# A change to a kernel

A Trainium2 kernel in raw Bass. Each change is traced through the code before it is run; then its result is given, and at the end why.

## The inputs

From the reference program:

~~~python
D_MODEL = 1024
BATCH = 1
SEQ = 256
DEPTH = 2
N_MIXERS = 2
PLE_DIM = 256
FFN_HIDDEN = ((8 * D_MODEL // 3 + 255) // 256) * 256
DA_HEADS = 8
DA_HEAD_DIM = D_MODEL // (2 * DA_HEADS)
Q_BLOCK = 128
NA_HEADS = 16
NA_HEAD_DIM = D_MODEL // NA_HEADS
GRID_W = 64
NA_KR = 8
NA_KC = 16
NORM_EPS = 1e-6
SUBLN_EPS = 1e-5
N_HEADS = 16
HEAD_DIM = D_MODEL // N_HEADS
HD = N_HEADS * HEAD_DIM
D_FF = ((8 * D_MODEL + 3 * 256 - 1) // (3 * 256)) * 256
BLOCK_Q = 128
N_A = DEPTH // 2
N_B = DEPTH - N_A
EPS = 1e-6
_drawn_inputs = setup_inputs
def setup_inputs(seed=0):
    out = dict(first_inputs(seed))
    for name, value in second_inputs(seed + 1).items():
        if name != "x":
            out[name + "_2"] = value
    return out
def setup_inputs(seed=0):
    import zlib
    import numpy as np
    out = dict(_drawn_inputs(seed))
    spreads = {}
    factors = {'norm_ple': 5.791,
     'da_lambda_k1': 8.0,
     'da_lambda_q2': 8.0,
     'na_b_qkv': 3.836,
     'attn_norm_g_2': 2.789,
     'shared_norm_g_2': 3.397,
     'shared_b_f_2': 5.372,
     'shared_k_norm_g_2': 8.0,
     'fox_q_norm_g_2': 8.0,
     'ple_norm_g_2': 8.0}
    for name, (base, spread) in spreads.items():
        noise = np.random.default_rng([zlib.crc32(name.encode()), seed]).standard_normal(out[name].shape)
        drawn = base * np.exp(spread * noise) if base else spread * noise
        out[name] = __import__('jax').numpy.asarray(drawn.astype(out[name].dtype))
    for name, factor in factors.items():
        out[name] = (out[name] * factor).astype(out[name].dtype)
    return out
~~~

## The kernel

This version passes the check below. Parts that the changes do not touch are left out, as marked.

~~~python
from contextlib import ExitStack
import math
import concourse.bass as bass
from concourse import mybir
F32 = mybir.dt.float32
F32R = mybir.dt.float32r
U16 = mybir.dt.uint16
BF16 = mybir.dt.bfloat16
ALU = mybir.AluOpType
ACT = mybir.ActivationFunctionType
AX_X = mybir.AxisListType.X
P = 128
S = 256
T = S // P
D = 1024
KB = D // P
F = 2816
GC_COLS = 256
NG = F // GC_COLS
PD = 256
HG = 4
L_DA, L_NA, L_SB, L_FX = range(4)
LAYERS = 4
SCALE = 0.125
# ... lines 25 to 29 left out
RING = 6
AHEAD = RING - 2
# ... lines 32 to 39 left out
def landed(u):
    return 32 * (u // RING + (u % RING > 1))
LO_AHEAD = AHEAD - 1
U_QKV = 0
QK_UNITS, V_UNITS = KB // 2, KB // 4
GROUP_UNITS = QK_UNITS + V_UNITS
U_WO = U_QKV + HG * GROUP_UNITS
SIDE_SLOT = U_WO + 6
GAIN_SLOT = 14
U_GU0 = U_WO + KB
U_FFN = U_GU0 + 4
U_DOWN_LAST = U_FFN + 6 * (NG - 1)
U_PROJ = U_DOWN_LAST + 2
U_GATE = U_PROJ + 2
UNITS = U_GATE + KB
G_WO, G_DOWN, G_GATE, GROUPS = 4, 5, 6, 7
def outs(b, L, g):
    if b < 2:
        return GROUPS * L + g
    return (GROUPS - HG // 2) * L + (g // 2 if g < G_WO else g - HG // 2)
def count(labels):
# ... lines 61 to 88 stand in the diff
    return [["turnp1", "pv0", "pv1" + place], ["turno" + place], [], [], [], []]
def steps(tables, L, s, place="front"):
    found = []
    for j in (range(HG) if L == L_FX and s == GROUP_UNITS + QK_UNITS else range(HG)[::-1]):
        r = s - GROUP_UNITS * j - QK_UNITS
        if L == L_FX and j == 0 and r > 0:
            r = r if r == 1 else r - 1 if r > 2 else -1
        if 0 <= r < len(tables[L]) + 3:
            names = tables[L][r] if r < len(tables[L]) else []
            if L == L_DA and j == HG - 1 and r >= LAST_PV:
                names = last_steps(tables)[r - LAST_PV]
            if j % 2 == 0 or (L == L_FX or joined(L)) and j < HG - 1:
                names = [x for x in names if x.rstrip("+*") not in V_WAITS[L]]
                names = names + [x + "+" for x in V_WAITS[L] if V_WAITS[L][x] == r]
# ... lines 103 to 107 left out
def keys(L, t):
    return P if L >= L_SB and t == 0 else S
def split_scores(L):
    return L < L_SB
def p_blocks(L, t):
    n = keys(L, t) // P
    if L == L_DA:
        return [(0, b, k) for b in range(2) for k in range(n)]
    return [(q, b, k) for q in range(2) for b in range(2) for k in range(n)]
def all_steps(L, s):
    return [x for place in ("front", "middle", "behind") for x in steps(PE_STEPS, L, s, place)]
def across(L, j):
    return L < L_FX and j > 0
def by_dma(L, j):
    return L in (L_NA, L_SB,) and j < HG - 1
P_TURN = count([(L, j, t) for L in range(LAYERS) for j in range(HG) for t in range(T) if by_dma(L, j)])
DVE_LEAD = 9
RS_SLOT = 6
ACROSS = count([(L, j, b) for L in range(LAYERS) for j in range(HG) for b in range(2)
                if across(L, j) and split_scores(L)])
def tiles_of(name):
    return [int(name[-1])] if name[-1] in "01" else range(T)
FORGET = {2: "flog", 3: "flogB", 5: "flogT", 6: "fcum"}
def halves_at(r):
    return (2 * r, 2 * r + 1)
def turn_events():
    ev = []
    for L in range(LAYERS):
        for s in range(UNITS):
            for n, first in enumerate((0, U_GU0, U_GATE - 1)):
                if s in (first, first + 1) and (L, n) != (0, 0):
                    ev += [("x", L, n, q) for q in halves_at(s - first)]
            if L == L_FX and s in FORGET:
                ev.append((FORGET[s], L))
            if L < L_FX and s == RS_SLOT:
                ev.append(("rs", L))
            for name, j in all_steps(L, s):
                if name.startswith("turnqk") and not across(L, j):
                    ev += [("qk", L, j, t) for t in tiles_of(name)]
                elif name == "scores1" and joined(L):
                    ev += [("s", L, j, q) for q in range(2)]
                elif name.startswith("turnp") and not by_dma(L, j):
                    t = int(name[-1])
                    ev += [("p", L, j, t, n) for n in range(len(p_blocks(L, t)) // 4)]
                elif name in ("pv0", "pv1"):
                    ev.append(("pv", L, j, int(name[-1])))
                elif name in ("turno", "pvt"):
# ... lines 155 to 161 left out
EV = {x: n for n, x in enumerate(EV_LIST)}
# ... lines 163 to 166 left out
ATT = count([(L, j, t) for L in range(LAYERS) for j in range(HG) for t in range(1 if joined(L) else T)])
SOFT = count([(L, j, t) for L in (L_DA, L_NA, L_FX) for j in range(HG) for t in range(T)])
# ... lines 169 to 172 left out
def unit_parts(L, s):
    if s < U_WO:
        b = s % GROUP_UNITS
        kv_gain = GAIN_SHARED if L == L_FX else GAIN_MIX[L]
        if b >= QK_UNITS:
            at = kv_gain + V_UNITS * 2 * (s // GROUP_UNITS % 2) + 2 * (b - QK_UNITS)
            return [(512 * k, 512 * k + 512, at + k) for k in range(2)]
        if L == L_FX:
# ... lines 181 to 183 left out
    if s < U_GU0:
        return [(0, 1024, GAIN_SUB if L == L_DA else None)]
    if s < U_DOWN_LAST:
        b = s - U_GU0 if s < U_FFN else (s - U_FFN) % 6
# ... lines 188 to 193 left out
def build(nc, a, out):
    ctx = ExitStack()
    with ctx:
# ... lines 197 to 202 left out
        raw = sb("raw", [P, RING, 1024])
        whi = sb("whi", [P, RING, 1024], F32R)
        wlo = sb("wlo", [P, RING, 1024], F32R)
# ... lines 206 to 221 left out
        bias = sb("bias", [P, T, HG, 1024])
# ... lines 223 to 264 left out
        dist = nab[:, :, 0:S]
# ... lines 266 to 268 left out
        rpb_dram = nc.dram_tensor("rpb_scratch", (120, 2, RPB_ROW), F32, kind="Internal").ap()
        nfc_dram = nc.dram_tensor("nfc_scratch", (16, S), F32, kind="Internal").ap()
        acc = [ps(f"acc{b}", [P, 512]) for b in range(4)]
        sc = ps("sc", [P, 2, 512])
        tb = [ps(f"turn{b}", [P, 512]) for b in range(2)]
        weights_in = [sem(f"weights_in{i}") for i in range(RING)]
# ... lines 275 to 283 left out
        p_planes, p_turned, p_joined = sem("p_planes"), [sem(f"p_turned{t}") for t in range(T)], sem("p_joined")
# ... lines 285 to 289 left out
        turn_out = [sem(f"turn_out{b}") for b in range(2)]
# ... lines 291 to 312 left out
        def acc_wait(eng, L, g, b, last):
            jobs = HG + HG // 2
            if g < HG:
                done, own = g + (g + b // 2) // 2 + 1, b % 2 == 0
            else:
                done, own = jobs + 3 * (g - HG) + b + 1, b < 3
            if own:
                eng.wait_ge(acc_done, (jobs + 3 * (GROUPS - HG)) * L + done)
            else:
                eng.wait_ge(unit_done, UNITS * L + last + 1)
        def wait_out(eng, e):
            eng.wait_ge(turn_out[e % 2], e // 2 + 1)
# ... lines 325 to 353 left out
        def _(sp):
            def load(u, parts, turns=0):
                if not isinstance(turns, int) or u >= RING:
                    sp.wait_ge(lo_done, turns * 6 + splits(u - RING))
                for dst, src, n in parts:
                    sp.dma_start(dst, src).then_inc(weights_in[u % RING], 16 * n)
# ... lines 360 to 380 left out
            def gu_parts(L, u, b, c0):
                gate, up, at = gate_up(L)
                dst = raw[:, u % RING, :].rearrange("p (k s c) -> p s k c", k=2, s=2)
                parts = []
                for sx, (w, off) in enumerate(((gate, 0), (up, at))):
                    src = w[2 * b * P:(2 * b + 2) * P, bass.ds(c0 + off, GC_COLS)]
                    parts.append((dst[:, sx], src.rearrange("(k p) c -> p k c", p=P), 1))
                return parts
            def turn_p(L, s):
                for name, j in steps(DVE_STEPS, L, s):
                    if name.startswith("planes" if L == L_NA else "post") and by_dma(L, j):
                        t = int(name[-1])
                        n = P_TURN[(L, j, t)]
                        sp.wait_ge(p_planes, n)
                        if n > T:
                            sp.wait_ge(p_joined, n - T)
                        sp.dma_start_transpose(p_target(L, t).rearrange("p (b s) -> p b s", s=P), p_source(L, j, t))\
                            .then_inc(p_turned[t], 16)
            for L in range(LAYERS):
                base = UNITS * L
                v_w = v_cols[L]
                for s in range(U_QKV, U_WO):
                    u, j, b = base + s, s // GROUP_UNITS, s % GROUP_UNITS
                    turn_p(L, s - DVE_LEAD)
                    if u < len(X_PARTS):
                        load_x(u)
                    if L == 0 and u > RING:
                        load_misc(u - RING - 1)
# ... lines 409 to 412 left out
                    elif b < QK_UNITS:
                        load(u, [(raw[:, u % RING, :], a["qk"][L, j, b], 2)])
                    else:
                        w, at = v_w
                        kb, c = 2 * (b - QK_UNITS) + V_UNITS * 2 * (j % 2), at + j // 2 * 512
                        load(u, [(raw[:, u % RING, :].rearrange("p (k c) -> p k c", k=2),
                                  w[kb * P:(kb + 2) * P, c:c + 512].rearrange("(k p) c -> p k c", p=P), 2)])
                    if u in ROWS_BEHIND:
                        t = ROWS_BEHIND[u]
                        sp.dma_start(h[:, t, :], a["x"][0, t * P:(t + 1) * P, :]).then_inc(x_in[t], 16)
                for kb in range(KB):
                    u = base + U_WO + kb
                    turn_p(L, U_WO + kb - DVE_LEAD)
                    load(u, [(raw[:, u % RING, :], rows(wo_w[L], kb, 0, D), 2)])
                for b in range(4):
                    u = base + U_GU0 + b
                    load(u, gu_parts(L, u, b, 0))
                def turn_planes():
                    for t in range(T):
                        sp.dma_start_transpose(planes_t.rearrange("p h k s -> p (h k) s")[:, :, t * P:(t + 1) * P],
                                               planes[:, t].rearrange("p h c -> p (h c)")).then_inc(planes_turned, 16)
                def ffn_body(i, turned):
                    for b in range(4):
                        u = base + U_FFN + b
                        load(u, gu_parts(L, u, b, i * GC_COLS + GC_COLS), i)
                        if b == turned:
                            turn_planes()
                    for b in range(2):
                        u = base + U_FFN + 4 + b
                        src = down_w[L].rearrange("(g k p) c -> g k p c", k=2, p=P)[bass.ds(i, 1), b]
                        load(u, [(raw[:, u % RING, :], src.rearrange("g p c -> p (g c)"), 2)], i)
# ... lines 444 to 447 left out
                def proj_parts(u, half):
                    dst = raw[:, u % RING, :].rearrange("p (k c) -> p k c", k=2)
                    return [(dst, proj_w[L][:, half * 512:half * 512 + 512].rearrange("(k p) c -> p k c", p=P), 2)]
                for b in range(2):
                    u = base + U_DOWN_LAST + b
                    load(u, [(raw[:, u % RING, :], rows(down_w[L], 2 * (NG - 1) + b, 0, D), 2)])
# ... lines 454 to 457 left out
                for kb in range(KB):
                    u = base + U_GATE + kb
                    load(u, [(raw[:, u % RING, :], rows(pgate_w[L], kb, 0, D), 2)])
# ... lines 461 to 467 left out
        def _(pool):
# ... lines 469 to 477 left out
            for t in range(T):
                pool.iota(dist[:, t, :], pattern=[[-1, S]], base=t * P, channel_multiplier=1,
                          allow_small_or_imprecise_dtypes=True).then_inc(iota_ready, 1)
            pool.wait_ge(iota_ready, T)
            for t in range(T):
                back = bias[:, t, HG - 1, 0:S]
                link(pool.tensor_scalar(back, dist[:, t, :], 0.0, -2.0, ALU.max, ALU.mult))
                pool.tensor_tensor(dist[:, t, :], dist[:, t, :], back, ALU.add).then_inc(dist_ready, 1)
            def alibi(j):
                pool.wait_ge(dist_ready, T)
# ... lines 488 to 497 stand in the diff
                pool.tensor_tensor(dst, dst, powm[:, 0:n], ALU.pow).then_inc(ready, 1)
            def norm(L, n):
                i = NORM[(L, n)] - 1
                pool.wait_ge(ss_ready, 2 * (SUMS[(L, n)] + 1))
                if (L, n) == (2, 0):
                    for t in range(T):
                        link(pool.tensor_scalar(rstd[:, i, t:t + 1], ss[:, i, t:t + 1], 1.0 / D, v2[:, t:t + 1],
                                                ALU.mult, ALU.add))
                    pool.tensor_tensor(rstd[:, i, :], rstd[:, i, :], powm[:, 0:2], ALU.pow).then_inc(rstd_ready, 1)
                    return
                rms(rstd[:, i, :], ss[:, i, :], 2, D, EPS, rstd_ready)
                if (L, n) == (1, 3):
                    link(pool.tensor_scalar(v2[:, :], ss[:, i, :], EPS / D, EPS * EPS, ALU.mult, ALU.add))
# ... lines 511 to 514 left out
            def head_rms(j):
                if j == 0:
                    link(pool.tensor_scalar(eps_h[:, :], ss[:, NORM[(L_FX, 0)] - 1, :], EPS / D, EPS * EPS,
                                            ALU.mult, ALU.add))
                for t in range(T):
                    pool.wait_ge(sh_ready, 2 * j + t + 1)
                    link(pool.tensor_scalar(r_h[:, t, :], ss_h[:, t, :], 1.0 / 64, eps_h[:, t:t + 1], ALU.mult,
                                            ALU.add))
                    pool.tensor_tensor(r_h[:, t, :], r_h[:, t, :], powm[:, 0:8], ALU.pow).then_inc(rh_ready, 1)
            def forget_load(j):
                pool.dma_start(bias[:, 1, j, :], nfc_dram[4 * j:4 * j + 4, :].rearrange("h (a c) -> a (h c)", a=1)
                               .to_broadcast([P, 4 * S])).then_inc(nfc_load[j], 16)
            def load_nab(j):
                src = a["na_b_qkv"].rearrange("a (s c) -> a s c", s=3)[:, :, j * 256:j * 256 + 256]
                pool.dma_start(nab[:, j % 2, :].rearrange("p (s c) -> p s c", s=3),
                               src.to_broadcast([P, 3, 256])).then_inc(nab_in[j % 2], 16)
            def later_tables():
# ... lines 532 to 541 left out
                link(pool.tensor_scalar(rpb_back[:, :, 0:31], rpb_rows[:, :, ::-1], 1.0, 1.0 / SCALE, ALU.mult,
                                        ALU.mult))
# ... lines 544 to 551 left out
            def rpb_gather(t, r2, j):
                for par in range(2):
                    src = bass.AP(tensor=rpb_dram.tensor,
                                  offset=((4 * j + par) * 15 + 7 - 2 * t - r2) * RPB_ROW + 15 - 63,
                                  ap=[[1, 64], [2 * 15 * RPB_ROW, 2], [1, 256]])
                    dst = bias[64 * r2:64 * r2 + 64, t, j, par * 512:par * 512 + 512]
                    pool.dma_start(dst.rearrange("p (x c) -> p x c", x=2), src).then_inc(rpb_in, 16)
            def rpb_window(t, j):
                for par in range(2):
                    b = bias[:, t, j, par * 512:par * 512 + 512].rearrange("p (r c) -> p r c", c=64)
                    last = pool.tensor_tensor(b, b, window[:, ::-1].unsqueeze(1).to_broadcast([P, 8, 64]), ALU.add)
                return last
            alibi(0)
            for L in range(LAYERS):
                if L == L_NA:
# ... lines 567 to 571 left out
                if L == L_DA:
                    alibi(1)
                    alibi(2)
                if L == L_FX:
                    head_rms(0)
                    pool.wait_ge(nfc_store, 16)
                for s in range(U_GU0):
                    if L == L_NA and s < U_WO and s % GROUP_UNITS == 0:
# ... lines 580 to 583 left out
                    for name, j in all_steps(L, s):
                        if L == L_FX and name == "evacqk":
# ... lines 586 to 598 left out
                if L == L_DA:
                    pool.wait_ge(rpb_store, 16)
                    pool.wait_ge(z_ready, ATT[(L_DA, HG - 1, T - 1)])
                    pieces = [(t, j) for t in range(T) for j in range(HG)]
                    for n, (t, j) in enumerate(pieces):
# ... lines 604 to 607 left out
                        last = rpb_window(t, j)
                    last.then_inc(bias_ready, T)
# ... lines 610 to 613 left out
        def _(act):
# ... lines 615 to 621 left out
            def split(u, parts, turns=0):
                act.wait_ge(weights_in[u % RING], turns * 32 + landed(u))
                if not isinstance(turns, int) or u >= RING:
                    act.wait_ge(unit_done, turns * 6 + (u - RING + 1))
# ... lines 626 to 647 left out
            def turn_x(L, n, quarters):
                for q in quarters:
# ... lines 650 to 652 left out
                    act.activation(xhi[:, 4 * hf:4 * hf + 4, t * P:(t + 1) * P],
                                   tb[e % 2][:, :].rearrange("p (k c) -> p k c", k=4), ACT.Copy).then_inc(turn_hi, 1)
            def attention(L, name, j):
                t = int(name[-1]) if name[-1] in "01" else 0
                B = j % 2
                kk = keys(L, t)
                zt = z[:, t, :].rearrange("p (x c) -> p x c", c=S)[:, :, 0:kk]
# ... lines 660 to 678 left out
                elif name.startswith("turnqk") and across(L, j):
# ... lines 680 to 683 left out
                    for b in range(2):
                        act.wait_ge(bank_out[b], GROUPS * L + j + 1)
                        for c in range(2):
                            n, src = 2 * b + c, qkv[:, B, b, c * S:(c + 1) * S]
                            if L == L_NA:
                                ins = act.activation(qkT[:, n, :], src, ACT.Identity,
                                                     bias=qk_bias[:, 4 * j + n:4 * j + n + 1])
# ... lines 691 to 693 left out
                elif name.startswith("turnqk"):
                    if L == 2 and j == 0:
                        act.wait_ge(fin_ready, T)
                    for t in tiles_of(name):
                        e = EV[("qk", L, j, t)]
                        act.wait_ge(turned, e + 1)
                        src = tb[e % 2][:, :].rearrange("p (k c) -> p k c", k=4)
                        dst = qkT[:, :, t * P:(t + 1) * P]
                        if split_scores(L):
                            act.activation(dst, src, ACT.Copy).then_inc(turn_hi, 1)
# ... lines 704 to 711 left out
                        ins.then_inc(turn_out[e % 2], 1)
                elif name.startswith("exp"):
                    if L == L_SB:
                        scores_wait(act, L, j, t)
                        if j and by_dma(L, j - 1):
                            act.wait_ge(p_joined, P_TURN[(L, j - 1, t)])
                        tmp = aT[:, t, :].rearrange("p (x c) -> p x c", c=S)[:, :, 0:kk]
                        act.activation(tmp, zt, ACT.Sigmoid, scale=-1.0)
                        act.activation(zt, zt, ACT.Sigmoid).then_inc(sp_ready, 1)
# ... lines 721 to 740 left out
                elif name.startswith("turnp"):
# ... lines 742 to 745 left out
                    if j and by_dma(L, j - 1):
                        act.wait_ge(p_joined, P_TURN[(L, j - 1, t)])
                    dst = aT[:, t, 0:512]
                    if kk == P:
                        dst = aT[:, t, :].rearrange("p (x k c) -> p x k c", k=2, c=P)[:, :, 0, :]
                        act.activation(dst, tb[e % 2][:, :].rearrange("p (x c) -> p x c", c=P), ACT.Copy)\
                            .then_inc(turn_out[e % 2], 1)
                    else:
                        act.activation(dst, tb[e % 2][:, :], ACT.Copy).then_inc(turn_out[e % 2], 1)
# ... lines 755 to 782 left out
            for L in range(LAYERS):
                base = UNITS * L
                for s in range(U_FFN):
# ... lines 786 to 825 left out
                    if L == L_FX and s == 3:
# ... lines 827 to 829 left out
                        act.activation(f2[:, :, :], f2[:, :, :], ACT.Ln, bias=1.0).then_inc(f_sp, 1)
# ... lines 831 to 837 left out
                act.wait_ge(unit_done, base + U_GU0 + 4)
# ... lines 839 to 874 left out
                ffn_body(NG - 2, last=True)
                for s in range(U_DOWN_LAST, UNITS):
                    if s in (U_PROJ + 1, U_GATE):
                        hf = s - U_PROJ - 1
                        for t in range(T):
# ... lines 880 to 883 left out
                            act.activation(z[:, t, hf * 512:hf * 512 + 512], sc[:, t, :], ACT.Copy)\
# ... lines 885 to 899 left out
        def _(dve):
# ... lines 901 to 905 left out
            def split(u, parts, turns=0):
                dve.wait_ge(hi_done, turns * 6 + splits(u))
                for c0, c1, g in parts:
                    w, hi, lo = (x[:, u % RING, c0:c1] for x in (raw, whi, wlo))
                    if g is None:
                        ins = dve.tensor_tensor(lo, w, hi.bitcast(F32), ALU.subtract)
                    else:
                        ins = dve.scalar_tensor_tensor(out=lo, in0=w, scalar=gain[:, g:g + 1],
                                                       in1=hi.bitcast(F32), op0=ALU.mult, op1=ALU.subtract)
                ins.then_inc(lo_done, 1)
            def split_part(u, k):
# ... lines 917 to 919 left out
                dve.scalar_tensor_tensor(out=lo, in0=w, scalar=gain[:, g:g + 1], in1=hi.bitcast(F32),
                                         op0=ALU.mult, op1=ALU.subtract).then_inc(lo_done, 1)
            def split_ahead(L, s):
                u = UNITS * L + s + LO_AHEAD
                if u < LAYERS * UNITS:
                    split(u, unit_parts(u // UNITS, u % UNITS))
            def lo_half(label, lo, hi, src, e, turns=0, per=0):
                dve.wait_ge(turn_hi, turns * per + SPLIT[label])
                dve.tensor_tensor(lo, src, hi.bitcast(F32), ALU.subtract).then_inc(turn_out[e % 2], 1)
            def turn_x(L, n, quarters):
                for q in quarters:
                    hf, t = halves(q)
                    e = EV[("x", L, n, q)]
                    at = (slice(None), slice(4 * hf, 4 * hf + 4), slice(t * P, (t + 1) * P))
                    lo_half(("x", L, n, q), xlo[at], xhi[at],
                            tb[e % 2][:, :].rearrange("p (k c) -> p k c", k=4), e)
            def add_to_h(L, g, last, quarters):
                for q in quarters:
                    hf, t = halves(q)
                    acc_wait(dve, L, g, q, last)
                    hq = h[:, t, hf * 512:hf * 512 + 512]
                    dve.tensor_tensor(hq, acc[q][:, :], hq, ALU.add).then_inc(bank_out[q], 1)
            def gated_side(L, quarters):
                for q in quarters:
# ... lines 944 to 947 left out
                    dve.tensor_tensor(aT[:, t, c], aT[:, t, c], z[:, t, c], ALU.mult).then_inc(gated, 1)
                    dve.wait_ge(gated, 4 * L + q + 1)
                    dve.tensor_tensor(h[:, t, c], h[:, t, c], aT[:, t, c], ALU.add).then_inc(bank_out[q], 1)
            def final_scaled():
                for q in range(4):
                    dve.wait_ge(bank_out[q], outs(q, 2, 0))
                for t in range(T):
                    dve.tensor_tensor(aT[:, t, :], h[:, t, :], fin_gain[:, :], ALU.mult).then_inc(scaled_ready, 1)
            def final_norm():
                dve.wait_ge(rstd_ready, NORM[(1, 3)])
                dve.wait_ge(turned, EV[("x", 2, 0, 3)] + 1)
                for t in range(T):
                    dve.scalar_tensor_tensor(out=h[:, t, :], in0=h[:, t, :], scalar=rs(1, 3, t),
                                             in1=fin_gain[:, :], op0=ALU.mult, op1=ALU.mult).then_inc(fin_ready, 1)
# ... lines 962 to 970 stand in the diff
                elif L in (L_NA, L_SB):
                    dve.wait_ge(bias_ready, HG + T)
                elif L == L_FX:
                    dve.wait_ge(bias_ready, HG + T + j + 1)
                if own:
                    dve.wait_ge(scores_done, ATT[(L, j, t)])
                else:
                    dve.wait_ge(turned, EV[("s", L, j, 1)] + 1)
                if L == L_SB:
                    m = (strict[:, S - kk:S] if t == 0 else strict[:, :]).unsqueeze(1)
                    scale = rs_scale[:, t:t + 1] if across(L, j) else SCALE
                    for q in range(2):
# ... lines 983 to 1001 stand in the diff
                    scores_wait(dve, L, j, t)
                    fq = nfc[:, t, 4 * j:4 * j + 4]
                    link(dve.tensor_tensor(mx[:, t, :], mx[:, t, :], fq, ALU.add))
                    dve.tensor_tensor(mx[:, t, :], mx[:, t, :], fq, ALU.subtract).then_inc(mx_ready, 1)
            def split_p(L, j, t):
                for h in range(2):
                    c = 4 * keys(L, t)
                    to = p_source(L, j, t)[:, h * c:(h + 1) * c].rearrange("p (x c) -> p x c", x=4)
                    ins = dve.tensor_copy(to, p_halves(z[:, t, :], L, t, h))
                ins.then_inc(p_planes, 1)
            def planes_p(L, j, t):
                dve.wait_ge(p_ready, SOFT[(L, j, t)] - SOFT[(L_DA, HG - 1, T - 1)])
                split_p(L, j, t)
            def after_exp(L, j, t):
                kk = keys(L, t)
                if L == L_SB:
                    zt = z[:, t, :].rearrange("p (x c) -> p x c", c=S)[:, :, 0:kk]
                    tmp = aT[:, t, :].rearrange("p (x c) -> p x c", c=S)[:, :, 0:kk]
                    dve.wait_ge(sp_ready, 2 * j + t + 1)
                    for x in range(4):
                        back = tmp[:, x, ::-1]
                        ins = dve.tensor_tensor_scan(back, back, zeros_sb[:, 0:1].to_broadcast([P, kk]), 1.0,
                                                     ALU.mult, ALU.add)
                    link(ins)
                    dve.tensor_tensor(zt[:, :, 0:kk - 1], zt[:, :, 0:kk - 1], tmp[:, :, 1:kk], ALU.mult)\
                        .then_inc(arg_ready, 1)
                    if by_dma(L, j):
# ... lines 1029 to 1032 left out
                if L == L_DA:
                    s0 = sums[:, t, 0:2]
                    dve.reciprocal(rsum[:, t, 2:4], sums[:, t, 2:4])
                    link(dve.scalar_tensor_tensor(out=eps_o[:, t, :], in0=s0, scalar=128 * SUB_EPS, in1=s0,
                                                  op0=ALU.mult, op1=ALU.mult))
                    link(dve.scalar_tensor_tensor(out=lamc[:, t, :], in0=s0, scalar=lam[:, 1:2],
                                                  in1=rsum[:, t, 2:4], op0=ALU.mult, op1=ALU.mult))
                    for b in range(2):
                        e0, e1 = (z[:, t, q * 512 + b * 256:q * 512 + b * 256 + 256] for q in range(2))
                        ins = dve.scalar_tensor_tensor(out=e0, in0=e1, scalar=lamc[:, t, b:b + 1], in1=e0,
                                                       op0=ALU.mult, op1=ALU.add)
# ... lines 1044 to 1046 left out
                zt = z[:, t, :].rearrange("p (x c) -> p x c", c=S)[:, :, 0:kk]
                dve.tensor_tensor(zt, zt, rsum[:, t, :].unsqueeze(2).to_broadcast([P, 4, kk]), ALU.mult)\
                    .then_inc(p_ready, 1)
                if by_dma(L, j) and L != L_NA:
                    planes_p(L, j, t)
            def attention(L, name, j):
                t = int(name[-1]) if name[-1] in "01" else 0
                B = j % 2
                if name == "evacqk" and across(L, j):
                    qk_scaling(L, j)
                elif name == "evacqk" and L in (L_DA, L_SB):
                    return
                elif name in ("evacqk", "evacv"):
                    if L != L_FX or name == "evacv":
                        dve.wait_ge(rstd_ready, NORM[(L, 0)])
                    half = name == "evacv"
                    if half and j % 2 == 0:
                        return
                    if L == L_NA and not half:
                        dve.wait_ge(nab_in[B], 16 * (j // 2 + 1))
                        for t in range(T):
                            acc_wait(dve, L, j, t, GROUP_UNITS * j + QK_UNITS - 1)
                            dve.scalar_tensor_tensor(out=qkv[:, B, t, 0:512], in0=acc[t][:, :],
                                                     scalar=rs(L, 0, t), in1=nab[:, B, 0:512], op0=ALU.mult,
                                                     op1=ALU.add).then_inc(bank_out[t], 1)
                    elif half:
                        for t in range(T):
                            acc_wait(dve, L, j, 2 + t, GROUP_UNITS * (j + 1) - 1)
                            dst = qkv[:, :, t, 512:768]
                            src = acc[2 + t][:, :].rearrange("p (x c) -> p x c", x=2)
                            if L == L_NA:
                                for n in range(2):
                                    dve.wait_ge(nab_in[n], 16 * (j // 2 + 1))
                                dve.scalar_tensor_tensor(out=dst, in0=src, scalar=rs(L, 0, t),
                                                         in1=nab[:, :, 512:768], op0=ALU.mult,
                                                         op1=ALU.add).then_inc(bank_out[2 + t], 1)
                            else:
                                dve.tensor_scalar(dst, src, rs(L, 0, t), None, ALU.mult).then_inc(bank_out[2 + t], 1)
                    if L == L_FX and not half:
                        for t in range(T):
                            dve.wait_ge(sq_ready, 2 * j + t + 1)
                            dve.tensor_reduce(ss_h[:, t, :], nab[:, t, 0:512].rearrange("p (x c) -> p x c", c=64),
                                              AX_X, ALU.add).then_inc(sh_ready, 1)
                elif name == "turnqk" and across(L, j):
                    for b in range(2):
                        dve.wait_ge(qk_hi, ACROSS[(L, j, b)])
                        for c in range(2):
                            n, src = 2 * b + c, qkv[:, B, b, c * S:(c + 1) * S]
# ... lines 1095 to 1102 left out
                elif name == "turnqk":
                    for t in range(T):
                        e, at = EV[("qk", L, j, t)], (slice(None), slice(None), slice(t * P, (t + 1) * P))
# ... lines 1106 to 1114 left out
                elif name == "mask":
                    dve.wait_ge(nfc_load[j], 16)
                    src = bias[:, 1, j, :].rearrange("p (x c) -> p x c", c=S)
# ... lines 1118 to 1120 left out
                    dve.tensor_tensor(src[:, :, P:S], src[:, :, P:S], m, ALU.add).then_inc(bias_ready, 1)
# ... lines 1122 to 1130 left out
                elif name.startswith("turnp"):
                    if ("p", L, j, t, 1) in EV:
                        e = EV[("p", L, j, t, 1)]
                        dve.wait_ge(turned, e + 1)
                        if j and by_dma(L, j - 1):
                            dve.wait_ge(p_joined, P_TURN[(L, j - 1, t)])
                        dve.tensor_copy(aT[:, t, 512:1024], tb[e % 2][:, :]).then_inc(turn_out[e % 2], 1)
                elif name in ("pv0", "pv1"):
                    e = EV[("pv", L, j, t)]
                    dve.wait_ge(ro_ready, 2 * j + t + 1)
                    dve.tensor_tensor(o[:, t, :].rearrange("p (x c) -> p x c", x=2),
                                      tb[e % 2][:, 0:256].rearrange("p (x c) -> p x c", x=2),
                                      r_o[:, t, :].unsqueeze(2).to_broadcast([P, 2, P]), ALU.mult)\
                        .then_inc(turn_out[e % 2], 1)
                elif name in ("turno", "pvt"):
                    e = EV[("o", L, j)]
                    at = (slice(None), slice(2 * j, 2 * j + 2))
                    lo_half(("o", L, j), olo[at], ohi[at], tb[e % 2][:, :].rearrange("p (k c) -> p k c", k=2), e)
            def qk_scaling(L, j):
                for b in range(2) if split_scores(L) else [1]:
                    acc_wait(dve, L, j, b, GROUP_UNITS * j + QK_UNITS - 1)
                    dst = qkv[:, j % 2, b, 0:512].rearrange("p (c s) -> p c s", c=2) if split_scores(L) else qk32[:, 2:4, :]
                    dve.tensor_tensor(dst, acc[b][:, :].rearrange("p (c s) -> p c s", c=2),
                                      rs_across.unsqueeze(1).to_broadcast([P, 2, S]), ALU.mult).then_inc(bank_out[b], 1)
            def hidden(L, banks, wait_base, turns=0, per=0):
                for t in range(T):
                    sg = aT[:, 0, t * 256:t * 256 + 256]
                    dve.wait_ge(sig_done, turns * per + (wait_base + t + 1))
                    dve.scalar_tensor_tensor(out=sg, in0=banks[t][:, 256:512], scalar=rs(L, 1, t), in1=sg,
                                             op0=ALU.mult, op1=ALU.mult).then_inc(gmid, 1)
# ... lines 1161 to 1186 left out
            for L in range(LAYERS):
                base = UNITS * L
                for s in range(U_FFN):
# ... lines 1190 to 1202 left out
                    if L < L_FX and s == RS_SLOT:
# ... lines 1204 to 1206 left out
                        dve.tensor_copy(rs_across, tb[e % 2][:, 0:S]).then_inc(turn_out[e % 2], 1)
# ... lines 1208 to 1213 left out
                    if L == L_FX and s == 2:
                        e = EV[("flog", L)]
                        dve.wait_ge(turned, e + 1)
                        dve.tensor_copy(fT, tb[e % 2][0:16, 0:S]).then_inc(turn_out[e % 2], 1)
                    if L == L_FX and s == 3:
# ... lines 1219 to 1228 left out
                        ins.then_inc(turn_out[e % 2], 1)
                    if L == L_FX and s == 5:
                        e = EV[("flogT", L)]
                        dve.wait_ge(turned, e + 1)
                        dve.tensor_copy(fT, tb[e % 2][0:16, 0:S]).then_inc(turn_out[e % 2], 1)
# ... lines 1234 to 1237 left out
                    if L == L_FX and s == 6:
# ... lines 1239 to 1242 left out
                        ins.then_inc(turn_out[e % 2], 1)
                        wait_out(dve, e)
                    if L == L_FX and s == 4:
                        dve.wait_ge(f_sp, 1)
                        link(dve.tensor_scalar(f[:, :, :], f[:, :, :], 0.0, 1.0 / SCALE, ALU.min, ALU.mult))
                        dve.scalar_tensor_tensor(out=f2[:, :, :], in0=f2[:, :, :], scalar=1.0 / SCALE,
                                                 in1=f[:, :, :], op0=ALU.mult, op1=ALU.subtract).then_inc(f_ready, 1)
# ... lines 1250 to 1254 left out
                    if L == L_DA and s == GAIN_SLOT:
                        g2 = gain[:, GAIN_MIX[L_SB]:GAIN_MIX[L_SB] + KB]
                        dve.tensor_tensor(g2, g2, gain[:, GAIN_FINAL:GAIN_ROWS], ALU.mult)
                        dve.tensor_scalar(gain[:, GAIN_SUB:GAIN_SUB + 1], gain[:, GAIN_SUB:GAIN_SUB + 1],
                                          math.sqrt(128.0) * (1.0 - LAM_INIT), None, ALU.mult).then_inc(gains_ready, 1)
# ... lines 1260 to 1271 left out
                    if L == L_SB and s == 8:
                        dst = wfg[:, :, :].rearrange("p k (j q b) -> p q k j b", q=2, b=2)
                        src = wf[:, :, :].rearrange("p k (j b q) -> p q k j b", q=2, b=2)
# ... lines 1275 to 1288 left out
                def turn_g(g):
                    for t in range(T):
                        e = EV[("g", L, g, t)]
                        at = (slice(None), slice(0, 2), slice(t * P, (t + 1) * P))
# ... lines 1293 to 1332 left out
        def _(pe):
            def use(e, turns=0):
                if e >= 2:
                    pe.wait_ge(turn_out[e % 2], turns + e // 2)
# ... lines 1337 to 1396 left out
            def qkv_unit(L, s):
# ... lines 1398 to 1406 left out
                first, last = kb == 0, kb == KB - 2
# ... lines 1408 to 1426 left out
            def across_unit(L, s, j, b):
                u, first, last = UNITS * L + s, b == 0, b == QK_UNITS - 1
# ... lines 1429 to 1442 left out
            def gu_unit(L, s, b, turns=0):
                u = UNITS * L + s
                ready(u, turns)
                for t in range(T):
                    dst = acc[t][:, :] if s < U_FFN else sc[:, t, :]
                    x_wait(L, 1, s, U_GU0, t)
# ... lines 1449 to 1490 left out
            def attention(L, name, j):
                t = int(name[-1]) if name[-1] in "01" else 0
                B = j % 2
# ... lines 1494 to 1501 left out
                elif name.startswith("scores"):
# ... lines 1503 to 1509 left out
                    own = (L, j, t) in ATT
                    at = None if own else [EV[("s", L, j, q)] for q in range(2)]
# ... lines 1512 to 1518 left out
                    kk = keys(L, t)
# ... lines 1520 to 1538 left out
                elif name.startswith("turnp"):
# ... lines 1540 to 1545 left out
                    else:
                        pe.wait_ge(p_ready, SOFT[(L, j, t)] - SOFT[(L_DA, HG - 1, T - 1)])
# ... lines 1548 to 1564 left out
                elif name == "pvt":
                    e = EV[("o", L, j)]
                    use(e)
                    for t in range(T):
                        if by_dma(L, j):
                            pe.wait_ge(p_joined, P_TURN[(L, j, t)])
# ... lines 1571 to 1733 left out
~~~

## The check

Each version is built for the chip and then run in the instruction-level simulator with its race detector on. The run must end, and the outputs must be finite and agree with the reference within bounds. A version can fail by a data race, a semaphore race, a deadlock, NaN or inf, wrong values, a read of memory that it has not written, or a refusal by the build. The simulator fills memory that was never written with NaN and refuses most reads of bytes that still belong to an earlier tile. The race detector takes semaphore waits and drains, with what follows from them, as order. Queue order serves between TensorE's matmuls and transposes, except in the row-tile case below; on another engine it does not order a compute instruction's write after an earlier compute instruction's read, whatever the distance. It also counts as data races, when nothing orders them, two engines on one PSUM bank and 32-partition quadrant, reads included; two matmuls from different row tiles of one tiling mode into one bank and quadrant; and two Pool instructions in which different Q7 cores both read or both write the same 16 partitions, the cores being counted from each operand's start partition. A wait on an engine's compute instruction covers its earlier compute instructions. Most reads of SBUF or PSUM bytes last written under another tensor's name are refused, padding included.

## Change 1, to the kernel above

~~~diff
--- before.py
+++ after.py
@@ -61,28 +61,28 @@
     return {x: n + 1 for n, x in enumerate(labels)}
 PE_STEPS = {
     L_DA: [["evacqk"], ["turnqk"], ["scores0"], ["scores1"], [], ["turnp0"], ["pv0", "turnp1"], ["pv1*"], ["turno*"]],
-    L_NA: [["evacqk"], ["turnqk"], ["scores0", "scores1"], [], [], ["turnp0"], ["turnp1"], ["pvt*"]],
+    L_NA: [["evacqk"], ["turnqk"], ["scores0", "scores1"], [], [], ["turnp0/"], ["turnp1"], ["pvt*"]],
     L_SB: [["evacqk"], ["turnqk"], ["scores0", "scores1"], [], [], ["turnp0"], ["turnp1"], ["pvt*"]],
     L_FX: [["evacqk"], [], ["turnqk0", "turnqk1/"], ["scores0"], ["scores1"], ["turnp0"], ["turnp1"], ["pvt*"]],
 }
 ACT_STEPS = {
     L_DA: [["evacqk"], ["turnqk"], [], ["exp0"], ["exp1"], ["turnp0"], ["pv0", "turnp1"], ["pv1*"], ["turno*"]],
-    L_NA: [["evacqk"], ["turnqk"], [], ["exp0"], ["exp1"], ["turnp0"], ["turnp1"], ["pvt*"], ["join0", "join1+"]],
+    L_NA: [["evacqk"], ["turnqk"], [], ["exp0"], ["exp1"], ["turnp0+"], ["turnp1"], ["pvt*"], ["join0"], ["join1+"]],
     L_SB: [["evacqk"], ["turnqk"], [], ["exp0"], ["exp1"], ["turnp0"], ["turnp1"], ["pvt*"], ["join0"], ["join1"]],
     L_FX: [["evacqk"], [], ["turnqk0", "turnqk1+"], [], ["exp0", "exp1+"], ["turnp0"], ["turnp1"], ["pvt*"]],
 }
 DVE_STEPS = {
     L_DA: [["evacqk"], ["turnqk"], ["evacv", "scores0"], ["scores1"], ["post0"], ["post1"], ["pv0", "turnp1"], ["pv1*"],
            ["turno*"]],
-    L_NA: [["evacqk"], ["turnqk"], ["evacv", "scores0", "scores1"], [], ["post0", "planes0"], ["turnp0", "post1"],
-           ["planes1", "turnp1"], ["pvt*"]],
+    L_NA: [["evacqk"], ["turnqk"], ["evacv", "scores0", "scores1"], [], ["post0", "planes0"], ["post1", "turnp0+"],
+           ["turnp1"], ["pvt*", "planes1"]],
     L_SB: [["evacqk"], [], ["evacv", "scores0", "scores1"], [], ["post0", "post1"], ["turnp0"], ["turnp1"], ["pvt*"]],
     L_FX: [["evacqk"], ["headnorm"], ["evacv"], ["mask", "scores0"], ["scores1", "post0"], ["turnp0", "post1"], ["turnp1"],
            ["pvt*"]],
 }
 def joined(L):
     return L in (L_NA, L_SB)
-V_WAITS = {L_DA: {"pv0": 8, "pv1": 9, "turno": 10}, L_NA: {"pvt": 9}, L_SB: {"pvt": 10}, L_FX: {"pvt": 8}}
+V_WAITS = {L_DA: {"pv0": 8, "pv1": 9, "turno": 10}, L_NA: {"pvt": 10}, L_SB: {"pvt": 10}, L_FX: {"pvt": 8}}
 LAST_PV = 6
 def last_steps(tables):
     place = "/" if tables is PE_STEPS else "+"
@@ -488,10 +488,8 @@
                 for blk in range(2):
                     slope = 2.0 ** -(2 * j + blk + 1)
                     for t in range(T):
-                        for par in range(2):
-                            at = par * 512 + blk * 256
-                            last = pool.tensor_scalar(bias[:, t, j, at:at + S], dist[:, t, :], slope, 1.0 / SCALE,
-                                                      ALU.mult, ALU.mult)
+                        last = pool.tensor_scalar(bias[:, t, j, blk * S:blk * S + S], dist[:, t, :], slope, 1.0 / SCALE,
+                                                  ALU.mult, ALU.mult)
                 last.then_inc(bias_ready, 1)
             def rms(dst, src, n, width, eps, ready):
                 link(pool.tensor_scalar(dst, src, 1.0 / width, eps, ALU.mult, ALU.add))
@@ -962,9 +960,11 @@
             def scores(L, j, t):
                 kk = keys(L, t)
                 zt = z[:, t, :].rearrange("p (x c) -> p x c", c=S)[:, :, 0:kk]
+                if L == L_NA and j and by_dma(L, j - 1):
+                    dve.wait_ge(p_planes, P_TURN[(L, j - 1, t)])
                 own = (L, j, t) in ATT
-                at = None if own else [EV[("s", L, j, q)] % 2 for q in range(2)]
-                src = [(sc[:, q, :] if own else tb[at[q]][:, :]).rearrange("p (b c) -> p b c", c=S)[:, :, 0:kk]
+                banks = None if own else [EV[("s", L, j, q)] % 2 for q in range(2)]
+                src = [(sc[:, q, :] if own else tb[banks[q]][:, :]).rearrange("p (b c) -> p b c", c=S)[:, :, 0:kk]
                        for q in range(2)]
                 if L == L_DA:
                     dve.wait_ge(bias_ready, j + 1)
@@ -983,19 +983,20 @@
                         ins = dve.scalar_tensor_tensor(out=zt[:, 2 * q:2 * q + 2, :], in0=src[q], scalar=scale,
                                                        in1=m.to_broadcast([P, 2, kk]), op0=ALU.mult, op1=ALU.add)
                         if not own:
-                            ins.then_inc(turn_out[at[q]], 1)
+                            ins.then_inc(turn_out[banks[q]], 1)
                     if own:
                         ins.then_inc(z_ready, 1)
                     return
                 for x in range(4):
-                    add, to, prod = bias[:, t, j, x * S:x * S + kk], zt[:, x, :], src[x // 2][:, x % 2, :]
+                    at = (x % 2 if L == L_DA else x) * S
+                    add, to, prod = bias[:, t, j, at:at + kk], zt[:, x, :], src[x // 2][:, x % 2, :]
                     if L == L_NA:
                         add, to, prod = (y.rearrange("p (r c) -> p r c", c=64) for y in (add, to, prod))
                         add = add[:, :, ::-1]
                     ins = dve.tensor_tensor_reduce(out=to, in0=prod, in1=add, scale=-SCALE, scalar=3e38, op0=ALU.add,
                                                    op1=ALU.min, accum_out=mx[:, t, x:x + 1])
                     if not own and x % 2:
-                        ins.then_inc(turn_out[at[x // 2]], 1)
+                        ins.then_inc(turn_out[banks[x // 2]], 1)
                 if own:
                     ins.then_inc(z_ready, 1)
                 if L == L_FX:
~~~

### Trace

1. The diff in order.
   - PE_STEPS[L_NA]: "turnp0" becomes "turnp0/". This touches turn events and the banks tb[0] and tb[1].
   - ACT_STEPS[L_NA]: "turnp0+"; join0 stays at index 8 and "join1+" moves to index 9. It touches aT, p_turned and p_joined.
   - DVE_STEPS[L_NA]: index 5 is post1, turnp0+; index 6 is turnp1; index 7 is pvt*, planes1. It touches z, p_source and p_planes.
   - V_WAITS[L_NA]: pvt goes from 9 to 10.
   - alibi: the loop over `par` goes, so only columns 0:512 of bias[:, t, j] are written.
   - scores: there is a new DVE wait on p_planes for L_NA, `at` is renamed `banks`, and the bias column becomes `(x % 2 if L == L_DA else x) * S`.

2. The constants: KB = 8, QK_UNITS = 4, V_UNITS = 2, GROUP_UNITS = 6, U_WO = 24, U_GU0 = 32. In L_NA and L_SB a table row r of group j falls in slot s = 6j + 4 + r.

3. Bias columns. The old writes went to par*512 + blk*256, with a value that depends only on blk. The old read was at x*256, with x = 2*par + blk. The new read is at (x % 2)*256: x = 0, 1, 2, 3 gives 0, 256, 0, 256. The slopes match and columns 512:1024 are not read in L_DA by these lines. For L_NA, rpb_gather writes both halves by `par * 512:par * 512 + 512` before rpb_window reads them. No unwritten read appears here.

4. The rename. `banks` is used in src and in both turn_out increments. `at` inside the loop over x no longer collides with it, since `ins.then_inc(turn_out[banks[x // 2]], 1)` uses the list. It is closed.

5. Can the new DVE wait on its own increment block? P_TURN for L_NA starts the count: (1,0,0)=1, (1,0,1)=2, (1,1,0)=3, up to (1,2,1)=6. The increments come from split_p, once per call.
   - planes0(0) is in slot 8 and planes1(0) in slot 11. scores(1) is in slot 6+4+2 = 12 and waits for 1 and 2. Both lie earlier on the DVE queue.
   - scores(3) in slot 24 waits for 5 and 6. planes0(2) is in slot 20 and planes1(2) in slot 23, both earlier.
   - The wait also orders the write of z after the reads by split_p. There is no self-block.

6. V and pvt. With V_WAITS 10, pvt(0), pvt(1) and pvt(2) fall in slots 14, 20 and 26. pvt(3) stays at r = 7, slot 29. `evacv` for the pairs runs at r = 2 of odd j, slots 12 and 24. pvt(0) at 14 follows 12. pvt(1) at 20 precedes the overwrite at 24. pvt(2) at 26 follows 24. The range test `r < len(tables[L]) + 3` is 11 for PE and DVE and 13 for ACT, so r = 10 is still reached everywhere.

7. aT between pvt(2) and turnp0(3). On ACT, pvt(2) is in slot 26 and turnp0+ of j = 3 in slot 27. The first has to wait for PE's event of pvt(2), if its handler is like the others (those lines are left out). The meaning of "/" and "+" is in left-out lines 103 to 107. The L_FX pair "turnqk1/" and "turnqk1+" and `place = "/" if tables is PE_STEPS else "+"` pair them the same way.

8. The joins. join0(j) and join1(j) are at r = 8 and 9. planes0(j+1) is at r = 10 in terms of j and follows post0(j+1). That needs exp0(j+1) at r = 9 on ACT, behind join0. planes1(j+1) needs exp1(j+1) at r = 10, behind join1. So a reuse of p_target appears covered, as far as the printed lines show.

9. Who issues the transposing DMA for each planes step? The SP code: `def turn_p(L, s): for name, j in steps(DVE_STEPS, L, s): if name.startswith("planes" if L == L_NA else "post") and by_dma(L, j)`. It is driven by the DVE table, so moving planes1 moves the DMA too. Its callers are `turn_p(L, s - DVE_LEAD)` for s in 0..23 and `turn_p(L, U_WO + kb - DVE_LEAD)` for kb in 0..7, with DVE_LEAD = 9.
   - First trips: s = 0 gives slot -9, with nothing in it. Slot 8, planes0(0), is reached at s = 17. Slot 11, planes1(0), at s = 20.
   - Middle: planes0(1) in slot 14 is reached at s = 23. planes1(1) in slot 17 at kb = 2. planes0(2) in slot 20 at kb = 5.
   - Last: kb = 7 gives slot 24 + 7 - 9 = 22. The scan ends at slot 22.

10. Where is planes1(2)? j = 2, r = 7 gives slot 12 + 4 + 7 = 23. In the old table planes1 stood at r = 6, slot 22, exactly the last one scanned. After the change nothing calls turn_p with 23. The next SP loop is printed in full: `for b in range(4): u = base + U_GU0 + b; load(u, gu_parts(L, u, b, 0))`, with no turn_p. ffn_body has none either.

11. Could L_SB hide or share the fault? There SP follows "post": post1(2) is at r = 4, slot 20, reached at kb = 5. It is unaffected, and its turn_p calls look at its own table only, so none picks up L_NA's missing DMA.

12. Could left-out lines 444 to 447 issue it? They stand behind the four gate/up loads and the definition of ffn_body. Even a call there would come late only if it stood before the further loads, and nothing printed suggests one, since the old last slot was 22 and needed none.

13. Consequence. DVE runs planes1(2) in slot 23 and p_planes reaches 6. No `dma_start_transpose` for (L_NA, 2, 1) is issued, so p_turned[1] misses 16. ACT's join1(2), slot 12+4+9 = 25, must wait for that DMA (the body is left out, but p_turned[1] has no other visible incrementer in L_NA). p_joined therefore stays below P_TURN[(1,2,1)] = 6.
   - PE's pvt(2) in slot 26 waits `pe.wait_ge(p_joined, P_TURN[(L, j, t)])`, with value 6 for t = 1. ACT's turnp1 of j = 3 waits for the same 6.
   - SP runs on to the loads whose lo_done depends on later DVE slots, and stops.

   A later layer cannot supply the count, because every engine has to leave L_NA first.

14. Weighing. The bias change, the rename, the self-wait and the moved pvt hold on the printed lines. The lost DMA for group 2, t = 1 is certain on every schedule, and it stops ACT and PE in layer L_NA before any output. A race in an unseen handler is possible but less supported. The forecast is a hang: instructions waiting for a transpose that SP never issues.

Verdict before the run: it deadlocks (chance of passing: 4 in 100).

### Result

The version deadlocked.

~~~text
DeadlockException: Deadlock detected!
simulate(): machine quiescent with 18 timeline(s) still parked — deadlock:
  core 0 I-1130: parked on SemWait { wait: SyncWait { sync_type: semaphore, id: 162, ant_name: Some("ss_ready"), wait_mode: sem_ge_imm, wait_value: Some(10), wait_reg: None }, receive_overhead_ns: 35 }
  core 0 I-1896: parked on SemWait { wait: SyncWait { sync_type: semaphore, id: 129, ant_name: Some("p_turned1"), wait_mode: sem_ge_imm, wait_value: Some(48), wait_reg: None }, receive_overhead_ns: 8 }
  core 0 I-347: parked on SemWait { wait: SyncWait { sync_type: semaphore, id: 113, ant_name: Some("lo_done"), wait_mode: sem_ge_imm, wait_value: Some(141), wait_reg: None }, receive_overhead_ns: 0 }
[cut]
~~~

## Trying a fix

Step 10 found this fault. The wait on p_turned1 for 48 is the third transpose of t = 1, that of (L_NA, 2, 1), so only 32 arrived. The ss_ready and lo_done waits are likely followers; the message is cut. SP must also scan slot 23.

~~~diff
--- before.py
+++ after.py
@@ -427,4 +427,5 @@
                 for b in range(4):
                     u = base + U_GU0 + b
+                    turn_p(L, U_GU0 + b - DVE_LEAD)
                     load(u, gu_parts(L, u, b, 0))
                 def turn_planes():
~~~

The scan now covers slots 23 to 26, so SP issues the transpose of planes1(2) before it loads unit 32 of the layer. DVE reaches slot 23 with loads already issued, and p_joined at 4 comes from join1(1) in slot 19, so SP should not block. No other layer has a DMA step in those slots, and no count moves. The remaining risk is a race in the moved turnp or planes steps, whose handlers are partly left out. Chance of passing: 80 in 100.

The patched version passed the check.

The pass confirms that SP needed the scan of slot 23, and the one hunk cures the fault with the change kept whole; it was not run on a chip. SP now waits on `p_planes` before the layer's first gate/up load. Slots 24 to 26 hold no planes or post step with `by_dma`, so those scans issue nothing. That the other two parked waits were followers was a guess at left-out lines; the pass agrees with it.

## Why change 1 failed

The rule comes from the code: a `wait_ge` needs an issued increment, and SP issues a transpose counted on `p_turned` only for a table slot that some `turn_p` call scans. Before the change the last planes entry of L_NA with `by_dma` stood in slot 22, exactly the last slot that the call with kb = 7 reaches.

A chip would hang too (not run), since the Trainium skill's page on debugging hangs names unsatisfiable semaphore waits as a cause.

The trace in hindsight. The forecast was right, by the right cause. Steps 9 and 10 decided it, and both hold. One sentence of step 12 is the wrong way round: a call in lines 444 to 447 would come late if it stood behind the further loads; whether one before them would be in time rests on left-out lines. The forecast did not rest on it. Step 13 rested on the left-out join body, and the message supports it. Step 12 guessed about left-out lines 444 to 447; the result settles that they do not supply the transpose in time. Steps 7 and 8 leaned on the unseen meaning of "/" and "+" and on unseen handlers. The deadlock alone does not clear them, but the patched version keeps those table entries and passes. The trace named no second fault, and none showed.

To carry over. When a schedule table entry moves to a later slot, recompute for the last group every engine's scan of that table. Here SP reads the DVE table at an offset of 9 and stopped at slot 22, so an entry at slot 23 lost its DMA.
